# A change to a kernel

A Trainium2 kernel in Tile. Each change is traced through the code before it is run; then its result is given, and at the end why.

## The inputs

From the reference program:

~~~python
D_MODEL = 1024
BATCH = 1
SEQ = 512
DEPTH = 2
DN_ALPHA = (2.0 * DEPTH) ** 0.25
DN_BETA = (8.0 * DEPTH) ** -0.25
LN_EPS = 1e-5
A_HEAD_DIM = 64
A_HEADS = (D_MODEL // 2) // A_HEAD_DIM
A_KV_HEADS = 2
IDX_HEADS = 4
IDX_DIM = 64
TOPK_MAX = 256
Q_BLOCK = 128
REL_BUCKETS = 32
REL_MAX_DIST = 128
B_HEADS = 4
B_VAL_DIM = (D_MODEL // 2) // B_HEADS
B_KEY_DIM = B_VAL_DIM // 2
GATE_RANK = 16
GATE_TAU = 16.0
GLA_CHUNK = 64
C_GROUP = 16
C_GROUPS = D_MODEL // C_GROUP
C_STATE = 64
MOE_GROUPS = 4
MOE_EXPERTS = 4
MOE_HIDDEN = 512
MOE_TOPK = 2
N_EVEN = (DEPTH + 1) // 2
N_ODD = DEPTH // 2
AB_SPLITS = (A_HEADS * A_HEAD_DIM, A_KV_HEADS * A_HEAD_DIM, A_KV_HEADS * A_HEAD_DIM,
             IDX_HEADS * IDX_DIM, IDX_DIM, IDX_HEADS,
             B_HEADS * B_KEY_DIM, B_HEADS * B_KEY_DIM, B_HEADS * B_VAL_DIM, GATE_RANK,
             B_HEADS * B_VAL_DIM)
AB_PROJ = 2644
AB_OUT = A_HEADS * A_HEAD_DIM + B_HEADS * B_VAL_DIM
~~~

The reference program's inputs, by name, type and shape:

~~~text
x: float32 [1, 512, 1024]
rel_bias: float32 [32, 8]
ab_w_in: float32 [1, 1024, 2644]
gla_gate_w2: float32 [1, 16, 256]
gla_gate_b: float32 [1, 256]
gla_norm_g: float32 [1, 512]
ab_w_out: float32 [1, 1024, 1024]
s5_w_in: float32 [1, 1024, 1024]
s5_lam_re: float32 [1, 64, 64]
s5_lam_im: float32 [1, 64, 64]
s5_log_dt: float32 [1, 64]
s5_b_re: float32 [1, 64, 64, 16]
s5_b_im: float32 [1, 64, 64, 16]
s5_c_re: float32 [1, 64, 16, 64]
s5_c_im: float32 [1, 64, 16, 64]
s5_d: float32 [1, 1024]
s5_glu_w1: float32 [1, 1024, 1024]
s5_glu_w2: float32 [1, 1024, 1024]
s5_w_out: float32 [1, 1024, 1024]
ln_mix_g: float32 [2, 1024]
ln_mix_b: float32 [2, 1024]
ln_ffn_g: float32 [2, 1024]
ln_ffn_b: float32 [2, 1024]
moe_r_coarse: float32 [2, 1024, 4]
moe_rb_coarse: float32 [2, 4]
moe_r_fine: float32 [2, 4, 1024, 4]
moe_rb_fine: float32 [2, 4, 4]
moe_w_gate: float32 [2, 4, 4, 1024, 512]
moe_w_up: float32 [2, 4, 4, 1024, 512]
moe_w_down: float32 [2, 4, 4, 512, 1024]
~~~

## The kernel

This version passes the check below. Parts that the changes do not touch are left out, as marked.

~~~python
import math
from contextlib import ExitStack
import concourse.bass as bass
import concourse.tile as tile
from concourse import mybir
from concourse._compat import with_exitstack
from concourse.masks import make_identity
F32 = mybir.dt.float32
F32R = mybir.dt.float32r
BF16 = mybir.dt.bfloat16
I32 = mybir.dt.int32
U8 = mybir.dt.uint8
AF = mybir.ActivationFunctionType
OP = mybir.AluOpType
# ... lines 15 to 17 left out
P = 128
D = 1024
KO = D // P
L = 512
NT = L // P
# ... lines 23 to 25 left out
SCORE_TAKEN = -3.4e38
# ... lines 27 to 35 left out
class Ctx:
    def __init__(self, tc, ctx):
# ... lines 38 to 64 left out
        self.before = k.tile([P, P], BF16, name="before")
        nc.gpsimd.affine_select(out=self.before, in_=self.ones, compare_op=OP.is_gt, fill=0.0, base=0,
                                pattern=[[1, P]], channel_multiplier=-1)
        self.n = 0
    def scope(self, es, name, bufs=1, side=None):
        return es.enter_context(self.tc.tile_pool(name=name, bufs=bufs, side=side or "left"))
# ... lines 71 to 86 left out
def rsqrt_eps(c, pool, out, var, n):
# ... lines 88 to 92 left out
    v.tensor_scalar(y, t.bitcast(I32), -0.5, 1597463007.0, op0=OP.mult, op1=OP.add)
    v.tensor_scalar_mul(h, t, -0.5)
    y = y.bitcast(F32)
    for i in range(3):
# ... lines 97 to 101 left out
        v.scalar_tensor_tensor(out if i == 2 else y, t, 1.5, y, op0=OP.add, op1=OP.mult)
# ... lines 103 to 113 left out
def normalize(eng, z, stats, g_bc, b_bc, out, view=lambda t: t):
    eng.scalar_tensor_tensor(z, z, stats[0], g_bc, op0=OP.subtract, op1=OP.mult)
    eng.scalar_tensor_tensor(out, view(z), stats[1], view(b_bc), op0=OP.mult, op1=OP.add)
# ... lines 117 to 123 left out
def even_mixer(c, x, w_in, rel_bias, gate_w2, gate_b, norm_g, w_out, ln_g, ln_b, rt, step):
    nc, tc = c.nc, c.tc
    acc = c.acc
    ab_s, a_s, i_s, d_s, v_s, o_s, b_s = (ExitStack() for _ in range(7))
    n_s = ExitStack()
    ngc = c.scope(n_s, "m_n").tile([P, 4], F32, name="ngc")
    ab = c.scope(ab_s, "m_ab")
# ... lines 131 to 141 left out
        for tb in range(NT):
# ... lines 143 to 150 left out
    lmask = ab.tile([P, P], F32, name="lmask")
    for t, fill in ((cmask, SCORE_MASK), (lmask, LOGIT_MASK)):
        nc.gpsimd.memset(t, 0.0)
        nc.gpsimd.affine_select(out=t, in_=t, compare_op=OP.is_ge, fill=fill, base=0,
                                pattern=[[-1, P]], channel_multiplier=1)
    gmask = ab.tile([P, P], I32, name="gmask")
    gm_f = pi.tile([P, P], F32, name="gm_f")
    nc.gpsimd.memset(gm_f, 1.0)
    nc.gpsimd.affine_select(out=gm_f, in_=gm_f, compare_op=OP.is_ge, fill=0.0, base=0,
# ... lines 160 to 167 left out
    far = ab.tile([P, 8], F32, name="far")
    nc.scalar.dma_start(far, bcast_row(rel_bias[31]))
    nc.gpsimd.tensor_scalar_mul(far, far, 8.0)
    w2 = pi.tile([P, 256], F32, name="w2")
    nc.scalar.dma_start(w2[64:80], gate_w2)
    gb = ab.tile([P, 2], F32, name="gb")
    with nc.allow_non_contiguous_dma(reason="768 values"):
        nc.scalar.dma_start(gb, gate_b.rearrange("(j p) -> p j", p=P))
        nc.scalar.dma_start(ngc, norm_g.rearrange("(j p) -> p j", p=P))
    rrow = pi.tile([8, 384], F32, name="rrow")
    nc.gpsimd.tensor_copy(rrow[:, 255:384], rb_row[:, 0:1].to_broadcast([8, 129]))
    n0 = 1
    while n0 < 256:
# ... lines 181 to 184 left out
        nc.gpsimd.tensor_copy(rrow[:, 256 - n1:256 - n0], rb_row[:, b:b + 1].to_broadcast([8, n1 - n0]))
        n0 = n1
    rr_d = c.dram.tile([8, P, 384], F32, name="rr_d")
    nc.gpsimd.dma_start(rr_d, rrow[:, None, :].to_broadcast([8, P, 384]))
# ... lines 189 to 210 left out
            c.mm3(ps, (xh[:, k, s], xl[:, k, s]), [t[:, k] for t in w], k == 0, k == KO - 1)
        return ps
    def turned(src, rows_=P):
        ps = c.psum().rearrange("p (t n) -> p t n", t=NT)
        for tb in range(NT):
            nc.tensor.transpose(ps[:, tb], src[:, tb * P:(tb + 1) * P], c.ident)
        return ps
    iq = pi.tile([P, 2, L], F32, name="iq")
    ikx = pi.tile([P, L], F32, name="ikx")
    ik2 = pi.tile([P, L], F32, name="ik2")
    vT = pi.tile([P, L], F32, name="vT")
    v_tm = ab.tile([P, NT, P], F32, name="v_tm")
    iw = ab.tile([P, NT, 4], F32, name="iw")
    aq = [ab.tile([P, 4, L], F32R, name=f"aq{i}") for i in "hl"]
    ak = [ab.tile([P, L], F32R, name=f"ak{i}") for i in "hl"]
    sel = [lmask] + [ab.tile([P, (tb + 1) * P], F32, name=f"sc{tb}") for tb in range(1, NT)]
    def scores(tb):
        n, sc = (tb + 1) * P, sel[tb]
        for h in range(4):
            ps = c.psum()
            q = slice((h % 2) * 64, (h % 2) * 64 + 64)
            nc.tensor.matmul(ps[:, :n], iq[q, h // 2, tb * P:(tb + 1) * P], (ik2 if h % 2 else ikx)[q, :n],
                             start=True, stop=True)
            r = pi.tile([P, 512], F32, tag="relu", name=f"relu{tb}{h}", bufs=2)
            nc.scalar.activation(r[:, :n], ps[:, :n], AF.Relu)
            if h == 0:
                nc.vector.tensor_scalar_mul(sc, r[:, :n], iw[:, tb, 0:1])
            else:
                nc.vector.scalar_tensor_tensor(sc, r[:, :n], iw[:, tb, h:h + 1], sc,
# ... lines 240 to 252 stand in the diff
        for _ in range(nbest):
            next(best, None)
        step(nstep)
    S = acc.rearrange("p t d -> p (t d)").rearrange("p (j k n) -> p j k n", j=2, k=8)
    def states(ch):
        tb, r = ch // 2, slice((ch % 2) * 64, (ch % 2) * 64 + 64)
        ps = c.psum()
        for j in range(2):
            nc.tensor.matmul(ps[:, j * 256:(j + 1) * 256], ke_tm[r, tb, j * P:(j + 1) * P],
                             bv[r, tb, j * 256:(j + 1) * 256], start=True, stop=True)
        for j in range(2):
            for s in range(2):
                k = slice(s * 64, s * 64 + 64)
                e = slice(s * P, (s + 1) * P)
                nc.vector.scalar_tensor_tensor(
                    S[k, j, ch + 1, e], S[k, j, ch, e], decay[k, j, ch:ch + 1],
                    ps[k, j * 256 + s * P:j * 256 + (s + 1) * P], op0=OP.mult, op1=OP.add)
    cv = lambda t: t.rearrange("p (c j) -> p c j", j=64)
    with tc.manual_schedule(engines={nc.tensor.engine, nc.vector.engine, nc.scalar.engine}):
        step(2)
        for tb in range(NT):
            def put(b0, ps, tb=tb):
                s = (slice(None), slice(b0, b0 + 4), slice(tb * P, (tb + 1) * P))
                c.split(xh[s], xl[s], ps)
            transpose_tiles(c, acc[:, tb], put)
        w = unit("wiq", (columns(0, 128), raw_i[:, :, 0:128]), (columns(128, 256), raw_i[:, :, 128:256]))
        step(2)
        ps = project(w, 0)
        nc.scalar.copy(iq[:, 0], ps)
        w_ik = unit("wik", (columns(0, 64), raw_i[:, :, 256:320]),
                    (lambda t: t[:, :, 64:96].rearrange("p k (a b) -> p k a b", a=2),
                     raw_bg[:, :, None, :].to_broadcast([P, KO, 2, 16])),
                    (lambda t: t[:, :, 96:128].rearrange("p k (a b) -> p k a b", a=8),
                     raw_i[:, :, None, 320:324].to_broadcast([P, KO, 8, 4])),
                    (columns(128, 256), raw_i[:, :, 324:452]))
        step(2)
        ps = project(w, 1)
        nc.scalar.copy(iq[:, 1], ps)
        raw_a = load((512, 640), (1092, 1348))
        step(2)
        ps = project(w_ik, 0)
        nc.scalar.copy(ikx, ps)
        nc.sync.dma_start(ik2[64:128], ikx[0:64])
        w_q = unit("wq0", queries(0, 0), queries(1, P))
        step(2)
        ps = project(w_ik, 1)
        nc.scalar.copy(vT, ps)
        nc.scalar.activation(iw, turned(ikx)[:, :, 96:100], AF.Copy, scale=1.0 / 16.0)
        pz = []
        for j in range(2):
            pz.append(c.psum())
            nc.tensor.matmul(pz[j], w2[64:80, j * P:(j + 1) * P], ikx[64:80], start=True, stop=True)
        scores(1)
        step(1)
        ps = project(w_q, 0)
        c.split(aq[0][:, 0], aq[1][:, 0], ps)
        nc.scalar.copy(v_tm, turned(vT))
        scores(2)
        w_r = unit("wq1", queries(2, 0), queries(3, P))
        raw_b = load((1348, 1604))
        fill(2)
        ps = project(w_q, 1)
        c.split(aq[0][:, 1], aq[1][:, 1], ps)
        scores(3)
        i_s.close()
        pd = c.scope(d_s, "m_d")
        qd = pd.tile([P, 2, L], F32, name="qd")
        ki = pd.tile([P, 2, L], F32, name="ki")
        ke_tm = pd.tile([P, NT, 256], F32, name="ke_tm")
        decay = pd.tile([P, 2, 8], F32, name="decay")
        z, a, e = ([acc[:, i, j * L:(j + 1) * L] for j in range(2)] for i in range(3))
        reset = acc[:, 3, 0:L]
        nc.gpsimd.memset(reset, 1.0)
        nc.gpsimd.memset(cv(reset)[:, :, 0:1], 0.0)
        for j in range(2):
            nc.vector.tensor_scalar_add(z[j], pz[j], gb[:, j:j + 1])
# ... lines 329 to 334 stand in the diff
        w_a = unit("wak", (columns(0, 256), raw_a[:, :, 0:256]))
        fill(2)
        ps = project(w_r, 1)
        c.split(aq[0][:, 3], aq[1][:, 3], ps)
        for j in range(2):
            nc.scalar.activation(a[j], a[j], AF.Ln, bias=1.0)
            nc.vector.scalar_tensor_tensor(z[j], z[j], 0.0, a[j], op0=OP.min, op1=OP.subtract)
        for j in range(2):
            nc.vector.tensor_tensor_scan(a[j], reset, z[j], 0.0, op0=OP.mult, op1=OP.add)
        fill(2, 1)
        ps = project(w_a, 0)
        c.split(ak[0], ak[1], ps)
        w_b = unit("wbq", (columns(0, P), raw_a[:, :, 256:384]), (columns(P, 256), raw_b[:, :, 0:P]))
        raw_v = load((1604, 2116))
        for j in range(2):
            nc.scalar.activation(e[j], a[j], AF.Exp, scale=1.0 / 16.0)
            nc.vector.tensor_copy(decay[:, j], cv(e[j])[:, :, 63])
            nc.vector.tensor_sub(cv(z[j]), cv(a[j])[:, :, 63:64].to_broadcast([P, 8, 64]), cv(a[j]))
            nc.scalar.activation(a[j], a[j], AF.Exp, scale=-1.0 / 16.0)
            nc.scalar.activation(z[j], z[j], AF.Exp, scale=1.0 / 16.0)
        fill(2, 1)
        ps = project(w_a, 1)
        nc.vector.scalar_tensor_tensor(qd[:, 0], ps, 0.125, e[0], op0=OP.mult, op1=OP.mult)
        w_k = unit("wbk", (columns(0, P), raw_b[:, :, P:]))
        raw_g = load((2132, 2644))
        fill(2, 1)
        def keys(j, ps):
            nc.vector.tensor_mul(ki[:, j], ps, a[j])
            nc.vector.tensor_mul(z[j], ps, z[j])
        ps = project(w_b, 0)
        nc.vector.scalar_tensor_tensor(qd[:, 1], ps, 0.125, e[1], op0=OP.mult, op1=OP.mult)
        fill(2, 1)
        ps = project(w_b, 1)
        keys(0, ps)
        w_v0 = unit("wv0", (columns(0, 256), raw_v[:, :, 0:256]))
# ... lines 370 to 376 stand in the diff
        for i in range(4):
            if nxt[i]:
                ws.append(unit(nxt[i][0], (columns(0, 256), nxt[i][1])))
            hs = slice((i % 2) * 256, (i % 2) * 256 + 256)
            for tb in range(NT):
                ps = rows(ws[i], tb)
                if i == 0 and tb < 2:
                    nc.scalar.copy(ke_tm[:, :, tb * P:(tb + 1) * P], turned(z[tb]))
                    if tb == 1:
                        nc.gpsimd.memset(S, 0.0)
                if pv is None:
                    pv = c.scope(v_s, "m_v")
                    bv = pv.tile([P, NT, 512], F32, name="bv")
                    gs = pv.tile([P, NT, 512], F32, name="gs")
                if i < 2:
                    nc.scalar.copy(bv[:, tb, hs], ps)
                else:
                    nc.scalar.activation(gs[:, tb, hs], ps, AF.Silu)
                    if 4 * i + tb < 15:
                        states(4 * i + tb - 8)
                fill(1 + (tb % 2), tb % 2)
        a_s.close()
        po_ = c.scope(o_s, "m_o", side="right")
        oh = po_.tile([P, KO, L], F32R, name="oh")
        ol = po_.tile([P, KO, L], F32R, name="ol")
        pb_ = c.scope(b_s, "m_b", side="right")
        toep = pb_.tile([P, 8, 256], F32, name="toep")
        nc.sync.dma_start(toep, bass.AP(tensor=rr_d.tensor, offset=rr_d.offset + 127,
                                        ap=[[383, P], [P * 384, 8], [1, 256]]))
        scb = [pb_.tile([P, P], F32, name=f"scb{i}") for i in range(4)]
        for t in scb:
            nc.gpsimd.memset(t, 0.0)
        class Block:
            def __init__(self, tb):
                t = lambda nm, *s: pb_.tile([P, *s], F32, tag=nm, name=f"{nm}{tb}", bufs=2)
                self.tb, self.ts, self.n = tb, slice(tb * P, (tb + 1) * P), (tb + 1) * P
                self.rsum, self.rmin, self.rinv = t("rsum", 8), t("rmin", 8), t("rinv", 8)
                self.po, self.lt, self.pt = None, {}, {}
            def bias(self, h):
                tb, n = self.tb, self.n
                bm = self.lt[h] = pb_.tile([P, 512], F32, tag="lt", name=f"lt{tb}{h}", bufs=6)
                near = min(n, 256)
                nc.gpsimd.tensor_add(bm[:, n - near:n], sel[tb][:, n - near:n], toep[:, h, 256 - near:])
                if n > near:
                    nc.gpsimd.tensor_scalar_add(bm[:, :n - near], sel[tb][:, :n - near], far[:, h:h + 1])
            def logits(self, h):
                n, j, g = self.n, h % 4, h // 4
                q = slice(g * 64, g * 64 + 64)
                ps = c.psum()
                c.mm3(ps[:, :n], [t[q, j, self.ts] for t in aq], [t[q, :n] for t in ak], True, True)
                lt, m = self.lt[h], self.rmin[:, h:h + 1]
                nc.vector.tensor_tensor_reduce(out=lt[:, :n], in0=ps[:, :n], in1=lt[:, :n], op0=OP.add,
                                               op1=OP.min, scale=-0.125, scalar=3.0e38, accum_out=m)
                nc.scalar.activation(lt[:, :n], lt[:, :n], AF.Exp, scale=-1.0, bias=m,
                                     accum_out=self.rsum[:, h:h + 1])
            def turn(self, h):
                pt = self.pt[h] = pb_.tile([P, NT, P], F32, tag="pt", name=f"pt{self.tb}{h}", bufs=3)
                def put(b0, ps):
                    if h % 2:
                        nc.vector.tensor_copy(pt[:, :ps.shape[1]], ps)
                    else:
                        nc.scalar.copy(pt[:, :ps.shape[1]], ps)
                transpose_tiles(c, self.lt[h][:, :self.n], put, nblk=self.tb + 1)
            def values(self, h):
                if self.po is None:
                    self.po = c.psum()
                for b in range(self.tb + 1):
                    nc.tensor.matmul(self.po[:, h * 64:(h + 1) * 64], self.pt[h][:, b],
                                     v_tm[:, b, (h // 4) * 64:(h // 4 + 1) * 64], start=(b == 0), stop=(b == self.tb))
            def scale(self):
                o = self.o = pb_.tile([P, 512], F32, tag="o", name=f"o{self.tb}")
                nc.vector.reciprocal(self.rinv, self.rsum)
                nc.vector.tensor_mul(o.rearrange("p (h d) -> p h d", h=8),
                                     self.po.rearrange("p (h d) -> p h d", h=8),
                                     self.rinv[:, :, None].to_broadcast([P, 8, 64]))
            def finish(self):
                transpose_tiles(c, self.o, lambda b0, ps: c.split(
                    oh[:, 0:4, self.ts], ol[:, 0:4, self.ts], ps), nblk=4)
        def linear():
            mv = pb_.tile([P, NT, 4, 2], F32, name="gmv")
            rs = pb_.tile([P, 4 * NT], F32, name="grs")
            for tb in range(NT):
                ts, pb = slice(tb * P, (tb + 1) * P), c.psum()
                for i in range(5):
# ... lines 461 to 476 left out
                    yield
# ... lines 478 to 481 left out
                yield
# ... lines 483 to 485 left out
            yield
            mv = mv.rearrange("p t h s -> p (t h) s")
            rsqrt_eps(c, pb_, rs, mv[:, :, 1], 4 * NT)
            yield
            for tb in range(NT):
                for h in range(4):
                    o, i = bv[:, tb, h * P:(h + 1) * P], 4 * tb + h
                    nc.vector.tensor_scalar(o, o, mv[:, i, 0:1], rs[:, i:i + 1], op0=OP.subtract, op1=OP.mult)
                nc.vector.tensor_mul(bv[:, tb], bv[:, tb], gs[:, tb])
                yield
                s = (slice(None), slice(4, 8), slice(tb * P, (tb + 1) * P))
                transpose_tiles(c, bv[:, tb], lambda b0, ps: c.split(oh[s], ol[s], ps), nblk=4)
                yield
# ... lines 499 to 503 left out
        for i in range(-2, len(todo) + 6):
            tb, h = at(i + 2)
            if h is not None:
                if h == 0 and tb:
                    blocks.append(Block(tb))
                blocks[tb].bias(h)
# ... lines 510 to 516 left out
            if h is not None:
                blocks[tb].turn(h)
# ... lines 519 to 527 left out
            fill(1, 1)
        for _ in linear:
# ... lines 530 to 535 left out
        raw, hs = c.raw(KO * 512).rearrange("p (k n) -> p k n", k=KO), slice(half * 512, half * 512 + 512)
        nc.sync.dma_start(raw, w_out.rearrange("(ko p) n -> p ko n", p=P)[:, :, hs])
        for k in range(4):
            nc.scalar.activation(raw[:, 4 + k], raw[:, 4 + k], AF.Copy, scale=ngc[:, k:k + 1])
        return raw
    out_projection(c, oh, ol, load_out, ln_g, ln_b, rt, step)
    o_s.close()
    n_s.close()
def by_k(t):
    return t.rearrange("q (p k) -> q k p", k=KO)
class Router:
    def __init__(self, c, es, ln_g, ln_b, r_coarse, rb_coarse, r_fine, rb_fine, name):
        self.c, self.name = c, name
        nc = c.nc
        self.pool = pool = c.scope(es, name)
        self.R = pool.tile([P, KO, 2, 20], F32, name=name + "R")
        self.rb = pool.tile([P, 20], F32, name=name + "rb")
        self.gb = pool.tile([P, 2, KO], F32, name=name + "gb")
        R = self.R[:, :, 0]
        with nc.allow_non_contiguous_dma(reason="router columns"):
            nc.gpsimd.dma_start(R[:, :, 0:4], r_coarse.rearrange("(p k) g -> p k g", p=P))
            for g in range(4):
                nc.gpsimd.dma_start(R[:, :, 4 + 4 * g:8 + 4 * g], r_fine[g].rearrange("(p k) e -> p k e", p=P))
            nc.gpsimd.dma_start(self.rb[:, 0:4], bcast_row(rb_coarse))
            nc.gpsimd.dma_start(self.rb[:, 4:20], bcast_row(rb_fine.rearrange("g e -> (g e)")))
            for i, v in enumerate((ln_g, ln_b)):
                nc.gpsimd.dma_start(self.gb[:, i], v.rearrange("(p k) -> p k", p=P))
        self.rg = pool.tile([P, 20], F32, name=name + "rg")
        self.lg = pool.tile([P, NT, 20], F32, name=name + "lg")
        self.h_d = c.dram.tile([L, D], F32, name=name + "h_d")
# ... lines 566 to 572 stand in the diff
                             start=(k == 0), stop=(k == KO - 1))
        nc.vector.tensor_copy(self.rg, ps[:, 0:20])
        nc.vector.tensor_add(self.rb, self.rb, ps[:, 20:40])
    def turn(self, tb, pool):
        c, nc = self.c, self.c.nc
        zT = pool.tile([P, KO, P], F32, tag="zT", name=f"{self.name}zT{tb}", bufs=2)
        z = by_k(c.acc[:, tb])
        for b0 in (0, 4):
            ps = c.psum().rearrange("p (b t) -> p b t", b=4)
            for b in range(4):
                nc.tensor.transpose(ps[:, b], z[:, b0 + b], c.ident)
            nc.scalar.copy(zT[:, b0:b0 + 4], ps)
        return zT
    def logits(self, tb, zT, stats, pool):
        c, nc = self.c, self.c.nc
        t = pool.tile([P, 21], F32, tag="lgt", name=f"{self.name}lgt{tb}", bufs=2)
        nc.vector.scalar_tensor_tensor(t[:, 20:21], stats[0], -1.0, stats[1], op0=OP.mult, op1=OP.mult)
        nc.vector.scalar_tensor_tensor(t[:, :20], self.rg, t[:, 20:21], self.rb, op0=OP.mult, op1=OP.add)
        ps = c.psum()
        for k in range(KO):
            nc.tensor.matmul(ps[:, :20], zT[:, k], self.R[:, k, 0], start=(k == 0), stop=(k == KO - 1))
        nc.vector.scalar_tensor_tensor(self.lg[:, tb], ps[:, :20], stats[1], t[:, :20], op0=OP.mult, op1=OP.add)
    def norm(self, tb, stats, g_bc, b_bc, pool):
        c, nc = self.c, self.c.nc
        z = c.acc[:, tb]
        h = pool.tile([P, D], F32, tag="ln_h", name=f"{self.name}h{tb}", bufs=2)
        h_k = h.rearrange("p (k q) -> p k q", k=KO)
        if tb < NT - 1:
            normalize(nc.vector, z, stats, g_bc, b_bc, h_k, by_k)
        else:
            nc.gpsimd.tensor_scalar(z, z, stats[0], stats[1], op0=OP.subtract, op1=OP.mult)
# ... lines 604 to 607 left out
    def first_max(self, v, out, m, tmp):
        nc, w = self.c.nc, self.c.w4
        nc.vector.tensor_reduce(m, v, axis=AX.X, op=OP.max)
        nc.vector.tensor_tensor(tmp, v, m[:, :, None].to_broadcast([P, NT, 4]), op=OP.is_equal)
        nc.vector.tensor_mul(tmp, tmp, w)
        nc.vector.tensor_reduce(self.mw, tmp, axis=AX.X, op=OP.max)
        nc.vector.tensor_tensor(out, tmp, self.mw[:, :, None].to_broadcast([P, NT, 4]), op=OP.is_equal)
    def route(self):
# ... lines 616 to 624 left out
        fm, rp, m8 = t("fm", NT, 16), t("rp", NT, 16), t("m8", NT, 8)
        v.tensor_scalar(ohg, ohg, -1.0, 3.0e38, op0=OP.add, op1=OP.mult)
        by_g = lambda x: x.rearrange("p t (g e) -> p t g e", g=4)
        v.tensor_tensor(by_g(fm), by_g(lf), ohg[:, :, :, None].to_broadcast([P, NT, 4, 4]), op=OP.add)
        for tb in range(NT):
            v.max(m8[:, tb], fm[:, tb])
        v.tensor_copy(key[:, :, 0:2], m8[:, :, 0:2])
        for tb in range(NT):
            v.match_replace(rp[:, tb], in_to_replace=key[:, tb], in_values=fm[:, tb], imm_value=3.3e38)
        s16, g16 = t("sel", NT, 16, dt=BF16), t("gate", NT, 16)
        v.tensor_scalar(s16, rp, 3.2e38, None, op0=OP.is_gt)
        eg, gw, w2 = t("eg", NT, 4), t("gw", NT), t("w2", NT)
        v.tensor_sub(g16, fm, m8[:, :, 0:1].to_broadcast([P, NT, 16]))
        v.tensor_sub(eg, gl, gm[:, :, None].to_broadcast([P, NT, 4]))
        v.tensor_sub(w2, m8[:, :, 1], m8[:, :, 0])
# ... lines 640 to 642 left out
        for tb in range(NT):
# ... lines 644 to 649 left out
        v.scalar_tensor_tensor(self.pos, ps[:, :NT], -9999.0, s16, op0=OP.add, op1=OP.mult)
        v.tensor_scalar_add(self.pos, self.pos, 9999.0)
        self.tok = t("tok", NT, 2, dt=BF16)
        nc.gpsimd.tensor_copy(self.tok[:, :, 0], c.pid[:, 0].to_broadcast([P, NT]))
        for tb in range(NT):
# ... lines 655 to 657 left out
        def weights():
            v.tensor_reduce(gw, eg, axis=AX.X, op=OP.add)
            v.scalar_tensor_tensor(gw, w2, 1.0, gw, op0=OP.add, op1=OP.mult)
            v.reciprocal(gw, gw)
            v.tensor_mul(g16, g16, s16)
            v.tensor_mul(g16, g16, gw[:, :, None].to_broadcast([P, NT, 16]))
# ... lines 664 to 678 left out
    def one_hot(self, pos, name):
        d = self.pool.tile([P, NT, P], BF16, tag="onehot", name=name, bufs=2)
        self.c.nc.vector.tensor_tensor(d, self.c.slot_i[:, None, :].to_broadcast([P, NT, P]),
                                       pos[:, :, None].to_broadcast([P, NT, P]), op=OP.is_equal)
# ... lines 683 to 690 left out
    def read_tokens(self, ds, idx, idxf):
# ... lines 692 to 695 left out
        nc.vector.scalar_tensor_tensor(idxf, q[:, :, 0], 4096.0, q[:, :, 1], op0=OP.add, op1=OP.add)
        nc.vector.tensor_copy(idx, idxf)
    def read_gates(self, ds, auxs, gcol):
        self.c.nc.vector.tensor_reduce(gcol, self.column_sums(ds, lambda e, tb: auxs[e][:, tb], 3),
                                       axis=AX.X, op=OP.add)
class Experts:
    def __init__(self, c, es, rt, weights, name):
        self.c, self.rt, self.w, self.name = c, rt, weights, name
# ... lines 704 to 723 left out
    def gather(self, n, idx):
        x = self.xe[n % 2]
        self.c.nc.gpsimd.indirect_dma_start(
            out=x, out_offset=None, in_=self.rt.h_d[:, :],
            in_offset=bass.IndirectOffsetOnAxis(ap=idx, axis=0), bounds_check=L - 1, oob_is_err=False)
        return x
    def turn(self, name, x):
# ... lines 731 to 757 left out
    def rows(self, name, py, idxf, gcol):
# ... lines 759 to 762 left out
        for half in range(2):
            hs = slice(half * 512, (half + 1) * 512)
            nc.scalar.activation(yh[:, hs], py[half], AF.Copy, scale=gcol)
            nc.vector.scalar_tensor_tensor(yl[:, hs], py[half], gcol, yh[:, hs].bitcast(F32),
                                           op0=OP.mult, op1=OP.subtract)
# ... lines 768 to 779 left out
    def beyond(self):
        c, nc, tc, rt, n = self.c, self.c.nc, self.c.tc, self.rt, self.name
        pool = rt.pool
        most = nc.values_load(rt.most[0:1, 0:1], min_val=0, max_val=L)
# ... lines 784 to 788 left out
        with tc.If(most > P):
            with tc.For_i(0, 16, 1) as e:
                nc.vector.tensor_copy(pos, rt.pos[:, :, bass.ds(e, 1)].rearrange("p t o -> p (t o)"))
                nc.vector.tensor_copy(aux, rt.aux[:, :, bass.ds(e, 1), :].rearrange("p t o n -> p t (o n)"))
                ws = [w.rearrange("g e a b -> (g e) a b")[bass.ds(e, 1)].rearrange("o a b -> (o a) b")
                      for w in self.w]
                for r in range(1, NT):
                    nc.vector.tensor_scalar_add(pos, pos, -float(P))
                    ds = [rt.one_hot(pos, f"{n}bd{r}")]
                    rt.read_tokens(ds, idx, idxf)
                    rt.read_gates(ds, [aux], gcol)
                    x = self.turn(f"{n}b{r}", self.gather(r, idx))
# ... lines 801 to 813 left out
    def run(self):
        c, rt, n = self.c, self.rt, self.name
# ... lines 816 to 822 left out
        def gather(e):
            return self.gather(e, rt.idx[:, e:e + 1])
        load(0)
        with c.tc.manual_schedule(engines={c.nc.tensor.engine, c.nc.scalar.engine, c.nc.vector.engine}):
            rt.route()
            tokens, gates = rt.slots(0, 2)
# ... lines 829 to 831 left out
            rt.weights()
            gates()
            x = self.turn(f"{n}0", xs[0])
            for i in range(1, 4):
                split(0, i)
            for e in range(16):
# ... lines 838 to 845 left out
                more = rt.slots(e + 2, 2) if e < 14 and e % 2 == 0 else ()
# ... lines 847 to 852 left out
                if e + 1 < 16:
                    x = self.turn(f"{n}{e + 1}", xs[e + 1])
# ... lines 855 to 867 left out
                ys[e] = self.rows(f"{n}{e}", py, rt.idxf[:, e:e + 1], rt.gcol[:, e:e + 1])
# ... lines 869 to 876 left out
def exp_parts(nc, pool, x, n, name):
    v = nc.vector
    t = lambda nm, dt=F32: pool.tile([P, n], dt, tag="exp_" + nm, name=f"{name}_{nm}")
# ... lines 880 to 882 left out
    v.tensor_scalar(k, x, 1.0 / math.log(2.0), 12582912.0, op0=OP.mult, op1=OP.add)
    v.tensor_scalar_add(k, k, -12582912.0)
    yield
    ln2 = float.fromhex("0x1.62ep-1")
    for part in (ln2, math.log(2.0) - ln2):
        v.scalar_tensor_tensor(x, k, -part, x, op0=OP.mult, op1=OP.add)
    v.tensor_scalar_mul(q, x, 1.0 / 5040.0)
    yield
    for d in (720.0, 120.0, 24.0, 6.0, 2.0, 1.0):
        v.scalar_tensor_tensor(q, q, 1.0 / d, x, op0=OP.add, op1=OP.mult)
    v.tensor_scalar(two, k, 127.0, 8388608.0, op0=OP.add, op1=OP.mult)
# ... lines 894 to 896 left out
def s5_setup(c, lam_re, lam_im, log_dt, b_re, b_im, c_re, c_im, d_skip, store):
    nc = c.nc
    v, gp = nc.vector, nc.gpsimd
    with ExitStack() as es:
        pool = c.scope(es, "su")
        t = lambda nm, *s, **k: pool.tile([P, *s], F32, name="su_" + nm, **k)
        q = {}
        for nm, src in (("lr", lam_re), ("li", lam_im), ("dt", log_dt)):
            row = pool.tile([32, P], F32, tag="row", name="su_row" + nm)
            if nm == "dt":
                two = pool.tile([32, 2], F32, name="su_two")
                nc.scalar.dma_start(two, src.rearrange("(j g) -> j g", g=2))
                v.tensor_copy(row.rearrange("j (g p) -> j g p", g=2), two[:, :, None].to_broadcast([32, 2, 64]))
            else:
                nc.scalar.dma_start(row, src.rearrange("(j g) p -> j (g p)", g=2))
            ps = c.psum()
            nc.tensor.transpose(ps[:, :32], row, c.ident[:32, :32])
            q[nm] = t(nm, 32)
            v.tensor_copy(q[nm], ps[:, :32])
        lr, li, dt = q["lr"], q["li"], q["dt"]
        dcol = pool.tile([32, 32], F32, name="su_d")
        with nc.allow_non_contiguous_dma(reason="1024 values"):
            nc.scalar.dma_start(dcol, d_skip.rearrange("(j r) -> r j", r=32))
        eye = pool.tile([32, 2, 16], F32, name="su_eye")
        v.tensor_copy(eye, c.ident[0:32, 0:32].rearrange("p (g c) -> p g c", g=2))
        v.tensor_add(eye[:, 0], eye[:, 0], eye[:, 1])
        yield
        tmp = {e: [t(f"tmp{i}{n}", 256) for i in range(2)] for e, n in ((v, "v"), (gp, "g"))}
        def cmul(eng, out, a, b, conj=False):
            n, dims = math.prod(out[0].shape[1:]), "xyz"[:len(out[0].shape) - 1]
# ... lines 927 to 938 stand in the diff
        x, th, mag, r8, nr = t("x", 32), t("th", 32), t("mag", 32), t("r8", 32), t("nr", 32)
        v.tensor_mul(x, lr, dt)
        v.tensor_mul(th, li, dt)
        two_k, e1 = yield from exp_parts(nc, pool, x, 32, "su_emg")
        v.scalar_tensor_tensor(mag, e1, 1.0, two_k, op0=OP.add, op1=OP.mult)
        v.tensor_mul(r8, mag, mag)
        v.tensor_mul(r8, r8, r8)
        v.tensor_mul(r8, r8, r8)
        yield
        n, k = t("n", 32), t("k", 32)
        v.tensor_scalar(n, th, 1.0 / TWO_PI, 12582912.0, op0=OP.mult, op1=OP.add)
        v.tensor_scalar_add(n, n, -12582912.0)
        for cc in (C1, C2, C3):
            v.scalar_tensor_tensor(th, n, -cc, th, op0=OP.mult, op1=OP.add)
        v.tensor_scalar(th, th, 3.1415925, -3.1415925, op0=OP.min, op1=OP.max)
        u, w = t("u", 2, 32), t("w", 2, 32)
        yield
        nc.scalar.activation(u[:, 1], th, AF.Sin)
        nc.scalar.activation(k, th, AF.Sin, scale=0.5)
        yield
        v.tensor_mul(k, k, k)
        v.tensor_scalar_mul(k, k, 2.0)
        v.tensor_scalar(u[:, 0], k, -1.0, 1.0, op0=OP.mult, op1=OP.add)
        v.tensor_mul(e1, e1, two_k)
        v.tensor_scalar_add(two_k, two_k, -1.0)
        v.tensor_add(e1, e1, two_k)
        v.tensor_mul(k, k, mag)
        v.tensor_sub(nr, e1, k)
        yield
# ... lines 968 to 973 left out
        while m < 8:
            cmul(v, [PW[:, i, m + 1:2 * m + 1] for i in range(2)], [PW[:, i, 1:m + 1] for i in range(2)],
                 [PW[:, i, m:m + 1].to_broadcast([P, m, 32]) for i in range(2)])
            m *= 2
            yield
# ... lines 979 to 981 left out
        yield
        cmul(v, [EL[:, i, 1] for i in range(2)], [u[:, i] for i in range(2)], [u[:, i] for i in range(2)])
        for T in (EL, EH):
# ... lines 985 to 989 left out
            while m < 8:
                cmul(v, [T[:, i, m + 1:2 * m + 1] for i in range(2)], [T[:, i, 1:m + 1] for i in range(2)],
                     [T[:, i, m:m + 1].to_broadcast([P, m, 32]) for i in range(2)])
                m *= 2
                yield
# ... lines 995 to 999 left out
        yield
# ... lines 1001 to 1005 left out
        v.tensor_mul(k, nr, li)
        v.tensor_sub(x, x, k)
        v.tensor_mul(cf[:, 1], x, den)
        yield
        Bz = [t(f"Bz{i}", 2, 2, 2, 16) for i in range(2)]
        for x in Bz:
            gp.memset(x, 0.0)
        K = pool.tile([32, 2, 15, 16], F32, name="su_K")
        gp.memset(K, 0.0)
        kd = c.dram.tile([NB, 32, 4, 240], F32, name="kd")
        def load(b):
            B, cr = t(f"B{b}", 2, 4, 16, tag="B"), t(f"cr{b}", 2, 2, 64, tag="cr")
            for i in range(2):
                nc.sync.dma_start(B[:, i], (b_re, b_im)[i][8 * b:8 * b + 8].rearrange("(j g) p c -> (g p) j c", g=2))
                src = (c_re, c_im)[i][8 * b:8 * b + 8].rearrange("g c p -> (g c) p")
                nc.sync.dma_start(cr[:, i], bass.AP(tensor=src.tensor, offset=src.offset, ap=[
                    list(src.ap[0]), [0, 2], list(src.ap[1])]))
            return B, cr
        def columns(b, i, n):
            return lambda first, half: store[b][:, first:first + i * 4 * n].rearrange(
                "p (i j n) -> p i j n", i=i, j=4)[:, :, 2 * half:2 * half + 2]
        loaded, late = load(0), []
        yield
        for b in range(NB):
            B, cr = loaded
            Bb, C = (t(f"{nm}{b}", 2, 4, 16, tag=nm) for nm in ("Bb", "C"))
            j4 = slice(4 * b, 4 * b + 4)
            cmul(gp, [Bb[:, i] for i in range(2)], [B[:, i] for i in range(2)],
                 [cf[:, i, j4, None].to_broadcast([P, 4, 16]) for i in range(2)])
            ps = c.psum().rearrange("p (i j g c) -> p i j g c", i=4, j=4, g=2)
# ... lines 1036 to 1041 stand in the diff
            if b + 1 < NB:
                loaded = load(b + 1)
            for half in range(2):
                js, jl = slice(4 * b + 2 * half, 4 * b + 2 * half + 2), slice(2 * half, 2 * half + 2)
                nm = f"{b}{half}"
                over = lambda X, i: X[:, i, jl, None, :].to_broadcast([P, 2, 8, 16])
                power = lambda i, first: PW[:, i, first:first + 8, js].rearrange("p s j -> p j s")[
                    :, :, :, None].to_broadcast([P, 2, 8, 16])
                bp = t("bp" + nm, 2, 2, 8, 16, tag="bp", bufs=2)
                cmul(gp, [bp[:, i] for i in range(2)], [over(Bb, i) for i in range(2)],
                     [power(i, 1) for i in range(2)])
                bz = Bz[half]
                for i in range(2):
                    for g in range(2):
                        r = slice(g * 64, g * 64 + 64)
                        gp.tensor_copy(bz[r, i, :, g], Bb[r, i, jl])
                yield
                for x in late:
                    x()
                    yield
                cw = t("cw" + nm, 2, 2, 8, 16, tag="cw")
                cmul(gp if b % 2 else v, [cw[:, i] for i in range(2)], [over(C, i) for i in range(2)],
                     [power(i, 0) for i in range(2)], conj=True)
                yield
                er = t("er" + nm, 3, 2, 64, tag="er")
                e_low = lambda i: EL[:, i, 1:9, js].rearrange("p s j -> p j s")[:, :, None, :].to_broadcast([P, 2, 8, 8])
                e_high = lambda i: EH[:, i, 0:8, js].rearrange("p s j -> p j s")[:, :, :, None].to_broadcast([P, 2, 8, 8])
                gp.tensor_copy(er[:, 2], r8[:, js, None].to_broadcast([P, 2, 64]))
                gp.memset(er[:, 2, :, 0:1], 0.0)
                cmul(v, [er[:, i].rearrange("p j (h l) -> p j h l", h=8) for i in range(2)],
                     [e_low(i) for i in range(2)], [e_high(i) for i in range(2)])
                def turn(b=b, half=half, bp=bp, cw=cw, er=er, nm=nm):
                    o1 = t("o1" + nm, 2, 2, P, tag="o1")
                    transpose_tiles(c, bp.rearrange("p i j s c -> p (i j s c)"),
                                    lambda b0, ps: nc.scalar.copy(o1.rearrange("p i j n -> p (i j) n"), ps), nblk=4)
                    nc.sync.dma_start(columns(b, 2, P)(0, half), o1)
                    nc.sync.dma_start(columns(b, 2, P)(1024, half), cw.rearrange("p i j s c -> p i j (s c)"))
                    nc.sync.dma_start(columns(b, 3, 64)(3072, half), er)
                def taps(b=b, half=half, bz=bz, cw=cw):
                    for j in range(2):
                        ps = c.psum()
                        for i in range(2):
# ... lines 1084 to 1089 stand in the diff
                    nc.sync.dma_start(kd[b, :, 2 * half:2 * half + 2], K.rearrange("p j s c -> p j (s c)"))
                    if half:
                        rows = kd[b].rearrange("(g c) j n -> g c j n", g=2)
                        for g in range(2):
                            dst = store[b][:, 2048:3072].rearrange("(s c) (j g n) -> g s c j n", s=8, j=4, g=2)[g]
# ... lines 1095 to 1101 stand in the diff
def s5_mixer(c, xT, x_done, w_in, store, glu_w1, glu_w2, w_out, ln_g, ln_b, rt):
    nc = c.nc
    xh, xl = xT
    c_s = ExitStack()
    def wsplit(pool, name, n, bufs=2):
        h = pool.tile([P, KO, n], F32R, tag="wh", name=name + "_h", bufs=bufs)
        l = pool.tile([P, KO, n], F32R, tag="wl", name=name + "_l", bufs=bufs)
        return h, l
    def load(w, lo, hi):
        t = c.raw(KO * (hi - lo)).rearrange("p (k n) -> p k n", k=KO)
        nc.sync.dma_start(t, w.rearrange("(k p) n -> p k n", p=P)[:, :, lo:hi])
        return t
    def load_cg(w, lo, hi):
        t = c.raw(KO * (hi - lo)).rearrange("p (k n) -> p k n", k=KO)
        for k in range(KO):
            nc.sync.dma_start(t[:, k], w[k * P:(k + 1) * P, lo:hi].rearrange("(g c) n -> c g n", c=16))
        return t
    pg = c.scope(c_s, "s_g")
    gh = pg.tile([P, KO, L], F32R, name="gh")
    gl = pg.tile([P, KO, L], F32R, name="gl")
    with ExitStack() as es:
        pool = c.scope(es, "s_a")
        u_d = c.dram.tile([NB, 8, P, 64], F32, name="u_d")
        y_d = c.dram.tile([NB, 8, P, 64], F32, name="y_d")
        t = lambda nm, b, *s, bufs=1: pool.tile([P, *s], F32, tag=nm, name=f"s_{nm}{b}", bufs=bufs)
        wv = {}
        def block_in(b):
            if b % 4 == 0:
                wv["raw"] = load(w_in, b * P, (b + 4) * P)
            if b % 2 == 0:
# ... lines 1132 to 1143 left out
        def block_mid(b):
# ... lines 1145 to 1160 left out
            eb = e[:, None, :].to_broadcast([P, 2, 256])
            def rotate(V, sign, out):
# ... lines 1163 to 1165 left out
                for i in range(2):
                    nc.vector.tensor_tensor(out[:, i], A[:, i], B[:, i], op=OP.add if i == sign else OP.subtract)
            rotate(V, 0, A)
            for i in range(2):
                nc.vector.tensor_tensor_scan(Z[:, i], r8, A[:, i], 0.0, op0=OP.mult, op1=OP.add)
# ... lines 1171 to 1192 left out
    rt.prepare()
# ... lines 1194 to 1220 left out
    out_projection(c, zh, zl, load_out, ln_g, ln_b, rt)
    z_s.close()
def out_projection(c, oh, ol, load, ln_g, ln_b, rt, step=lambda n: None):
    nc, acc = c.nc, c.acc
    with ExitStack() as es:
# ... lines 1226 to 1231 left out
        for half in range(2):
# ... lines 1233 to 1237 left out
        def project(tb, half):
# ... lines 1239 to 1243 left out
            nc.vector.scalar_tensor_tensor(zs, zs, ALPHA, ps, op0=OP.mult, op1=OP.add)
        with c.tc.manual_schedule(engines={nc.tensor.engine, nc.vector.engine}):
            for tb in range(NT + 1):
                if tb < NT:
                    project(tb, 0)
                if tb:
                    zT = rt.turn(tb - 1, pc)
                    rt.norm(tb - 1, stats, lng, lnb, pc)
                if tb < NT:
                    project(tb, 1)
                if tb:
                    rt.logits(tb - 1, zT, stats, pc)
# ... lines 1256 to 1259 left out
def trunk(ctx: ExitStack, tc: tile.TileContext, x, rel_bias, ab_w_in, gla_gate_w2, gla_gate_b, gla_norm_g,
# ... lines 1261 to 1266 left out
    def moe(layer, mixer):
        with ExitStack() as es:
            rt = Router(c, es, ln_mix_g[layer], ln_mix_b[layer], moe_r_coarse[layer], moe_rb_coarse[layer],
                        moe_r_fine[layer], moe_rb_fine[layer], f"r{layer}")
            mixer(rt)
            with ExitStack() as es2:
                Experts(c, es2, rt, (moe_w_gate[layer], moe_w_up[layer], moe_w_down[layer]), f"e{layer}").run()
# ... lines 1274 to 1279 left out
    def first(rt):
        setup = s5_setup(c, s5_lam_re[0], s5_lam_im[0], s5_log_dt[0], s5_b_re[0], s5_b_im[0], s5_c_re[0],
                         s5_c_im[0], s5_d[0], store)
        def step(n):
            for _ in range(n):
                next(setup, None)
        step(1)
        even_mixer(c, x[0], ab_w_in[0], rel_bias, gla_gate_w2[0], gla_gate_b[0], gla_norm_g[0], ab_w_out[0],
                   ln_mix_g[0], ln_mix_b[0], rt, step)
        for _ in setup:
# ... lines 1290 to 1298 left out
        for tb in range(NT):
# ... lines 1300 to 1304 left out
    moe(1, lambda rt: s5_mixer(c, (xh, xl), x_s.close, s5_w_in[0], store, s5_glu_w1[0], s5_glu_w2[0],
                                 s5_w_out[0], ln_mix_g[1], ln_mix_b[1], rt))
# ... lines 1307 to 1309 left out
        for tb in range(NT):
# ... lines 1311 to 1336 left out
~~~

## The check

Each version is built for the chip and then run in the instruction-level simulator with its race detector on. The run must end, and the outputs must be finite and agree with the reference within bounds. A version can fail by a data race, a semaphore race, a deadlock, NaN or inf, wrong values, a read of memory that it has not written, or a refusal by the build. The simulator fills memory that was never written with NaN and refuses most reads of bytes that still belong to an earlier tile. Tile gives a tile its slot at its first write; tiles of one tag take their slots in the order in which the code first writes them, while other ready work may be reordered; a deadlock over slots is found when the kernel is built.

## Change 1, to the kernel above

~~~diff
--- before.py
+++ after.py
@@ -240,13 +240,14 @@
                                                op0=OP.mult, op1=OP.add)
         nc.vector.tensor_add(sc[:, n - P:], sc[:, n - P:], cmask)
     def best():
-        for tb in range(1, NT):
-            sc = sel[tb]
-            m8 = ab.tile([P, 8], F32, tag="m8", name=f"m8_{tb}", bufs=2)
-            for _ in range(16):
-                nc.vector.max(m8, sc)
-                nc.vector.match_replace(sc, in_to_replace=m8, in_values=sc, imm_value=SCORE_TAKEN)
-                yield
+        m8 = ab.tile([P, NT, 8], F32, name="m8")
+        for _ in range(16):
+            for tb in range(1, NT):
+                nc.vector.max(m8[:, tb], sel[tb])
+            for tb in range(1, NT):
+                nc.vector.match_replace(sel[tb], in_to_replace=m8[:, tb], in_values=sel[tb], imm_value=SCORE_TAKEN)
+            yield
+        for sc in sel[1:]:
             nc.vector.tensor_scalar(sc, sc, -3.39e38, LOGIT_MASK, op0=OP.is_gt, op1=OP.mult)
     best = best()
     def fill(nbest, nstep=0):
@@ -329,6 +330,7 @@
             nc.scalar.activation(a[j], z[j], AF.Abs)
         fill(2)
         ps = project(w_r, 0)
+        rt.prepare()
         for j in range(2):
             nc.scalar.activation(a[j], a[j], AF.Exp, scale=-1.0)
         c.split(aq[0][:, 2], aq[1][:, 2], ps)
@@ -370,7 +372,6 @@
         fill(2, 1)
         ps = project(w_k, 0)
         keys(1, ps)
-        rt.prepare()
         ws = [w_v0]
         nxt = [("wv1", raw_v[:, :, 256:]), ("wg0", raw_g[:, :, 0:256]), ("wg1", raw_g[:, :, 256:]), None]
         pv = None
@@ -566,7 +567,7 @@
     def prepare(self):
         c, nc, R = self.c, self.c.nc, self.R[:, :, 0]
         for i in (1, 0):
-            nc.vector.tensor_mul(self.R[:, :, i], R, self.gb[:, i, :, None].to_broadcast([P, KO, 20]))
+            nc.gpsimd.tensor_mul(self.R[:, :, i], R, self.gb[:, i, :, None].to_broadcast([P, KO, 20]))
         ps = c.psum()
         for k in range(KO):
             nc.tensor.matmul(ps[:, 0:40], c.ones32, self.R[:, k].rearrange("p i n -> p (i n)"),
@@ -927,12 +928,12 @@
             view = lambda f: f[:, :n].rearrange(
                 f"p ({' '.join(dims)}) -> p {' '.join(dims)}", **dict(zip(dims, out[0].shape[1:])))
             t0, t1 = (view(x) for x in tmp[eng])
-            eng.tensor_mul(t0, a[0], b[0])
-            eng.tensor_mul(t1, a[1], b[1])
-            eng.tensor_tensor(out[0], t0, t1, op=OP.add if conj else OP.subtract)
-            eng.tensor_mul(t0, a[0], b[1])
+            eng.tensor_mul(out[0], a[0], b[0])
+            eng.tensor_mul(t0, a[1], b[1])
+            eng.tensor_mul(out[1], a[0], b[1])
             eng.tensor_mul(t1, a[1], b[0])
-            eng.tensor_tensor(out[1], t1, t0, op=OP.subtract if conj else OP.add)
+            eng.tensor_tensor(out[0], out[0], t0, op=OP.add if conj else OP.subtract)
+            eng.tensor_tensor(out[1], t1, out[1], op=OP.subtract if conj else OP.add)
         v.tensor_scalar_min(lr, lr, -1e-4)
         two_k, e1 = yield from exp_parts(nc, pool, dt, 32, "su_edt")
         v.scalar_tensor_tensor(dt, e1, 1.0, two_k, op0=OP.add, op1=OP.mult)
@@ -1036,6 +1037,8 @@
             for i in range(2):
                 nc.tensor.transpose(ps[:, i].rearrange("p j g c -> p (j g c)"),
                                     cr[:, i].rearrange("p a b -> p (a b)"), c.ident)
+            yield
+            for i in range(2):
                 for g in range(2):
                     r = slice(g * 64, g * 64 + 64)
                     v.tensor_scalar_mul(C[r, i], ps[r, i, :, g], -1.0 if i else 1.0)
@@ -1084,6 +1087,8 @@
                             nc.tensor.matmul(ps[0:32, :P], bz[:, i, j].rearrange("p g c -> p (g c)"),
                                              cw[:, i, j].rearrange("p s c -> p (s c)"), start=(i == 0), stop=(i == 1))
                         nc.scalar.copy(K[:, j, 7:15].rearrange("p s c -> p (s c)"), ps[0:32, :P])
+                def skip(b=b, half=half):
+                    for j in range(2):
                         jj = 4 * b + 2 * half + j
                         v.scalar_tensor_tensor(K[:, j, 7], eye[:, 0], dcol[:, jj:jj + 1], K[:, j, 7],
                                                op0=OP.mult, op1=OP.add)
@@ -1095,7 +1100,7 @@
                             src = bass.AP(tensor=rows.tensor, offset=rows[g].offset,
                                           ap=[[16, 8], *[list(x) for x in rows[g].ap[:-1]], [1, P]])
                             nc.sync.dma_start(dst, src)
-                late = [turn, taps]
+                late = [turn, taps, skip]
                 yield
         for x in late:
             x()
~~~

### Trace

1. Hunks in order.
- `best()`: one `m8` tile `[P, NT, 8]` replaces the tagged pair. The row blocks are now walked inside each of 16 rounds, and the thresholding comes after all rounds.
- `rt.prepare()`: moved from after `keys(1, ps)` to after `project(w_r, 0)`. It takes one `c.psum()` tile and writes `rg` and `rb`.
- `prepare`: the two multiplies into `self.R` move to gpsimd.
- `cmul`: products go into `out[0]` and `out[1]`, which are later read back in place.
- `s5_setup` block loop: a `yield` now sits between the transposes of `cr` and the reads of `ps` into `C`.
- `taps` is split, with `skip` as a third entry of `late`.

2. New order in `best()`. The first `next(best, None)` creates `m8`, then issues `nc.vector.max(m8[:, tb], sel[tb])` for tb = 1, 2, 3, then three `match_replace` calls, then yields. One trip therefore touches sc1 (128x256), sc2 (128x384) and sc3 (128x512). In the old code the first 16 trips touched sc1 only, trips 17 to 32 sc2, and trips 33 to 48 sc3. The question is whether all three are written before the first trip.

3. Writers of `sel[tb]`: the list is built by `ab.tile(...)` with no fill. Inside `scores(tb)`, the h == 0 pass writes `nc.vector.tensor_scalar_mul(sc, r[:, :n], iw[:, tb, 0:1])`, h = 1 to 3 accumulate, and then `cmask` is added to the last 128 columns. No other printed line before `scores(tb)` writes sc1 to sc3.

4. Call order in the manual schedule: `scores(1)`, `step(1)`, `project(w_q, 0)`, the v_tm copy, `scores(2)`, `unit("wq1", ...)`, `load((1348, 1604))`, `fill(2)`, `project(w_q, 1)`, two splits, `scores(3)`. `fill(nbest)` runs `for _ in range(nbest): next(best, None)`, so `fill(2)` makes two trips before `scores(3)` is called.
 - Trip 1: max over sc1 and sc2 is good, since both are complete. Then comes `nc.vector.max(m8[:, 3], sel[3])` over 512 columns that no instruction has written.
 - Trip 1, second half: `match_replace(sel[3], in_values=sel[3])` reads them again and writes them.
 - Trip 2 repeats this.

5. Could reordering put `scores(3)` first? The region is `tc.manual_schedule(engines={nc.tensor.engine, nc.vector.engine, nc.scalar.engine})`, and both the max and the scores writes are vector instructions, so they stay in written order. Dependencies are also taken in traced order, where the max comes first and the h == 0 write is a later writer. Nothing makes the early max wait for a value. `sel[3]` is its own name and tile, so no earlier tile's legitimate data stands there for it.

6. What would follow if the read were let through: `scores(3)` overwrites sc3, wiping the two marks. The generator has 16 rounds in all, so sc3 would receive only 14 rounds of 8, 112 removals instead of 128. Rows of the last block would then keep too few selected keys. This wrong value sits behind the read in step 4.

7. Middle and last trips. The fills with nbest = 2, up to the one before `project(w_k, 0)`, number 8, so round 16 is issued there. The next trip, in the `rows` loop, runs the three `tensor_scalar` thresholdings. Attention's `bias` comes after the loop, so the thresholds precede it. `m8[:, 0]` is never read. Legality: max writes 8 values and match_replace reads 8, as before.

8. `prepare` earlier. `R`, `gb` and `rb` are loaded by gpsimd DMAs in the Router constructor, and Tile orders the multiply behind them. i = 1 writes `R[:, :, 1]` from index 0, then i = 0 scales index 0 in place, so index 1 still sees the raw R. All operands are SBUF, which GpSimd may access. The PSUM tile is read by a vector copy and a vector add inside `prepare`, while `ps` of `project(w_r, 0)` stays live until `c.split`; that makes two live tiles, and `pz` has already been read by `tensor_scalar_add`. The size of the PSUM pool is left out.

9. `cmul` aliasing. `out[0]` is written before `a[0]` is used again for `out[1]`, so out equal to a or b would break it.
 - PW doubling: out is m+1..2m, inputs are 1..m; for m = 4, 5..8 against 1..4, disjoint.
 - The same holds for `T`, and `EL[:, i, 1]` comes from `u`.
 - `Bb`, `bp`, `cw` and `er` are separate from their inputs.
 - Calls in left-out lines cannot be judged.
 - Arithmetic for conj false: a0b0 - a1b1 and a1b0 + a0b1; for conj true: a0b0 + a1b1 and a1b0 - a0b1. These equal the old forms.

10. `yield` after the transposes. The PSUM tile is now held until the next `step`. In the `rows` loop a step comes every second tb, with a few tiles between (two rows, up to two states, turned). The early stretch without steps, holding `scores(2)` and `scores(3)`, falls after 12 steps. The printed yields before the block loop (eye, the two exp_parts, range reduction, sine, PW doubling, EL/EH doublings) exceed that, so no held tile meets it. Pool depth is unseen, so this is only a small residual risk.

11. `skip` runs after `taps`, one yield later and in the same `late` list. It reads `K[:, j, 7]` written by the scalar copy and then issues the `kd` store. The next half's `taps` comes after it, so K is not overwritten before the store is traced. Its loop variable j is its own. This holds.

12. Weighing. The fault met on every schedule is step 4: in the first `fill(2)`, the max over `sel[3]` precedes `scores(3)`. Missing rounds for sc3 would be a later consequence, and a PSUM slot cycle from step 10 is only possible. The forecast is a refused or NaN-filled read of never-written memory.

Verdict before the run: it reads memory that it has not written, or goes out of bounds (chance of passing: 2 in 100).

### Result

The version read memory that it had not written, or went out of bounds.

~~~text
RuntimeError: Attempt to read data for sbuf tensor sc3_237 (id: 56) accessed memory that's uninitialized
~~~

## Trying a fix

Step 4 found it: `sc3_237` in the message is `sel[3]`, read by trip 1's max before `scores(3)`. A repair must put all `scores` calls ahead of trip 1. Moving the first `fill(2)` behind `scores(3)` keeps all 16 rounds and leaves PSUM allocation order alone.

~~~diff
--- before.py
+++ after.py
@@ -312,8 +312,8 @@
         w_r = unit("wq1", queries(2, 0), queries(3, P))
         raw_b = load((1348, 1604))
-        fill(2)
         ps = project(w_q, 1)
         c.split(aq[0][:, 1], aq[1][:, 1], ps)
         scores(3)
+        fill(2)
         i_s.close()
         pd = c.scope(d_s, "m_d")
~~~

Every row block is complete before the first max, so sc3 also gets its full 16 rounds and 128 removals. The moved `fill(2)` has `nstep=0` and takes no PSUM tile; the trip count before `project(w_k, 0)` stays 16, and `m8` is still made before `i_s.close()`. What may remain hidden is a `cmul` call in left-out lines whose output aliases an input, or the tile held across the new `yield`; both look unlikely. Chance of passing: 88 in 100.

The patched version passed the check.

The pass confirms that the unwritten read is gone with the rest of the change kept; no chip ran it, and no hunk ran alone. The patch cures the fault. It gives up issuing two rounds ahead of `project(w_q, 1)` and its split. "must put all `scores` calls ahead of trip 1" is too strong: early trips could leave out `sel[3]` and make up its rounds later.

## Why change 1 failed

The deciding rule is that no memory is read before it has been written; it comes from the check's statement and the message, and the order comes from the code. Before the change the same `fill(2)` was harmless: the generator finished 16 rounds on `sel[1]` before touching `sel[2]`.

A chip would be harmed too (not run), by the code's arithmetic: two rounds' marks lost, as step 6 counts.

The trace in hindsight. Step 4 decided it, resting on the writers listed in step 3 and the written order in step 5. The recount agrees: 8 fills of 2 trips make 16 rounds, widths are 256, 384 and 512 columns, 12 setup steps are printed before the stretch without steps, and 112 stands against 128. One detail of step 4 is false: it counts two splits between `project(w_q, 1)` and `scores(3)`, where the code has one call, `c.split(aq[0][:, 1], aq[1][:, 1], ps)`. The order of the trips and the writers is not affected. Step 6 speaks of "the two marks": two rounds of 8 leave 16 marks in a row, which its count of 112 against 128 already has. Step 10 rested on an unseen PSUM pool depth and possible unseen steps, and step 9 left some `cmul` calls unjudged. The patched version keeps the added `yield`, the split `skip`, the reordered `cmul` and the earlier `rt.prepare()`, and leaves the step calls where they were. Its pass shows that the slot cycle feared in step 10 does not arise there and that no `cmul` call fails the check. The lost rounds of step 6 are absent from it.

To carry over. When a generator's loops are interchanged so that each trip touches every tile, list the trips issued before each tile's writers are done. A caller's trip count that was safe for the old order can now read a tile not yet written, or not yet complete.
